# A change to a kernel

A Trainium2 kernel in Tile. Each change is traced through the code before it is run; then its result is given, and at the end why.

## The inputs

From the reference program:

~~~python
D_MODEL = 1024
BATCH = 1
SEQ = 256
DEPTH = 1
N_MEM = 256
HEAD_DIM = 64
N_GMLP_GROUPS = 6
N_FOX_HEADS = 6
N_MEM_HEADS = 4
D_GMLP = N_GMLP_GROUPS * HEAD_DIM
D_FOX = N_FOX_HEADS * HEAD_DIM
D_MEMQ = N_MEM_HEADS * HEAD_DIM
D_MIX = D_GMLP + D_FOX + D_MEMQ
D_IN = 2 * D_GMLP + 3 * D_FOX + N_FOX_HEADS + D_MEMQ
CHUNK = 128
Q_BLOCK = 128
D_FF = 4 * D_MODEL
RMS_EPS = 1e-6
NEG_INF = -1e30
N_META = 16
D_SSD = D_MODEL
D_CONF = D_MODEL
D_MIX_2 = D_SSD + D_CONF
SSD_HEADDIM = 64
SSD_HEADS = D_SSD // SSD_HEADDIM
SSD_GROUPS = 4
SSD_HPG = SSD_HEADS // SSD_GROUPS
SSD_STATE = 128
SSD_CONV = 4
SSD_CHUNK = 128
D_XBC = D_SSD + 2 * SSD_GROUPS * SSD_STATE
CONF_KERNEL = 31
D_IN_2 = D_SSD + D_XBC + SSD_HEADS + 2 * D_CONF
PEER_HEADS = 8
PEER_NKEYS = 128
PEER_EXPERTS = PEER_NKEYS * PEER_NKEYS
PEER_DKEY = 256
PEER_TOPK = 16
PEER_BLOCK = 256
EPS = 1e-5
_drawn_inputs = setup_inputs
def setup_inputs(seed=0):
    out = dict(first_inputs(seed))
    for name, value in second_inputs(seed + 1).items():
        if name != "x":
            out[name + "_2"] = value
    return out
def setup_inputs(seed=0):
    import zlib
    import numpy as np
    out = dict(_drawn_inputs(seed))
    spreads = {}
    factors = {'norm_mem': 6.666,
     'norm_mix_w_2': 4.013,
     'ssd_conv_b_2': 8.0,
     'ssd_D_2': 62.6,
     'ssd_norm_w_2': 15.317,
     'conf_conv_b_2': 8.0,
     'conf_ln_g_2': 23.21,
     'conf_ln_b_2': 44.579,
     'norm_ffn_w_2': 16.738,
     'norm_final_w_2': 8.099,
     'gmlp_v_norm': 5.36}
    for name, (base, spread) in spreads.items():
        noise = np.random.default_rng([zlib.crc32(name.encode()), seed]).standard_normal(out[name].shape)
        drawn = base * np.exp(spread * noise) if base else spread * noise
        out[name] = __import__('jax').numpy.asarray(drawn.astype(out[name].dtype))
    for name, factor in factors.items():
        out[name] = (out[name] * factor).astype(out[name].dtype)
    return out
~~~

## The kernel

This version passes the check below. Parts that the changes do not touch are left out, as marked.

~~~python
from contextlib import ExitStack
import concourse.bass as bass
import concourse.tile as tile
from concourse import mybir
from concourse._compat import with_exitstack
F32 = mybir.dt.float32
F32R = mybir.dt.float32r
I32 = mybir.dt.int32
U32 = mybir.dt.uint32
AF = mybir.ActivationFunctionType
OP = mybir.AluOpType
AX = mybir.AxisListType
PSUM = bass.MemoryType.PSUM
P = 128
T = 256
TM = 272
D = 1024
_COLS = [
    ("pre_mix", 8), ("post_mix", 8), ("pre_ffn", 8), ("post_ffn", 8), ("mem", 8), ("mix2", 8),
# ... lines 20 to 34 left out
NROW = _o
NCST = 5 * P + 8
BUDGET = dict(
    qk=1.5, kv=7.03, u=2.75, wo=2.51, diag=2.05,
    conf_c=0.995, xbc_c=1.4, conv=1.0,
    z=3.3, z_b=0.867, dt_wait=0.0575, ln_wait=6.66, wo2=3.32, wo2_b=5.58, gn_b=0.1,
    q=0.772, q_b=1.27, select=1.21, down=1.05,
)
FFN_WAIT, MIX_WAIT = 4.5, 5.5
# ... lines 44 to 50 stand in the diff
HOLD = 2
WARM = 6, 0, 5
# ... lines 53 to 58 stand in the diff
        self.gens = []
        self.width = width
        self.turn = 0
        self.debt = 0.0
    def add(self, gen):
        self.gens.append(gen)
    def run(self, budget):
        self.debt += budget
        blocked = 0
        while self.gens and self.debt > 0:
            n = min(self.width, len(self.gens))
            i = self.turn % n
            try:
                cost = next(self.gens[i])
            except StopIteration:
                self.gens.pop(i)
                continue
            self.turn = i + 1
            if cost is None:
                blocked += 1
                if blocked >= n:
                    break
            else:
                blocked = 0
                self.debt -= cost
        if not self.gens or blocked:
            self.debt = 0.0
    def drain(self):
        while self.gens:
            self.run(1e9)
        self.debt = 0.0
def queued(tc, gen):
    nc = tc.nc
    while True:
# ... lines 93 to 99 left out
        while traced[k] is not last:
            k -= 1
        for i in traced[k + 1:]:
            if i.engine in (mybir.EngineType.Activation, mybir.EngineType.DVE):
                prev = next((x for x in reversed(traced[:k + 1]) if x.engine == i.engine), None)
                if prev is not None:
                    tc.add_manual_dep(i, prev.name, mybir.DependencyInfo(
                        mybir.DependencyClass.NoSync, mybir.DependencyReason.DATA), reason="keep_in_program_order")
        yield cost
def together(*gens):
    gens = list(gens)
    while gens:
        blocked = 0
        for g in list(gens):
# ... lines 114 to 125 left out
def tile_two_blocks(ctx: ExitStack, tc: tile.TileContext, A, out):
    nc = tc.nc
    bg = Background()
    ch = Background(width=WIDTH)
    bge = Background()
    cpool = ctx.enter_context(tc.tile_pool(name="cpool", bufs=1))
# ... lines 132 to 140 left out
    iota = cst[:, 4 * P:5 * P]
    o5 = 5 * P
    inv1024, inv256 = cst[:, o5:o5 + 1], cst[:, o5 + 1:o5 + 2]
    eps1, eps2 = cst[:, o5 + 2:o5 + 3], cst[:, o5 + 3:o5 + 4]
# ... lines 145 to 148 left out
    rows = cpool.tile([P, NROW], F32, name="rows")
    def row(name):
        w = dict(_ROWS)[name]
        return rows[:, _ROW[name]:_ROW[name] + w]
    cnt = [0]
    hold = []
    def load_split(src, shape):
        cnt[0] += 1
        n = 1
        for s in shape[1:]:
            n *= s
        pat = {2: None, 3: "p (a b) -> p a b"}[len(shape)]
        def view(t):
            t = t[:, :n]
            return t if pat is None else t.rearrange(pat, a=shape[1])
# ... lines 164 to 167 left out
        with ExitStack() as es:
            if hold:
                for ins in hold.pop():
# ... lines 171 to 194 left out
    def proj_fm_k(src, ah, al, outs, first, last, chain, budget=0.0):
# ... lines 196 to 205 left out
        for j, (t0, n) in enumerate(tiles):
# ... lines 207 to 222 left out
        for j, (t0, n) in enumerate(tiles):
# ... lines 224 to 226 left out
    def fold(eng, parts, out=None, pin=False):
        a = parts[0] if out is None else out
        first = eng.tensor_add(a, parts[0], parts[1])
        if pin:
            tc.keep_in_program_order(first)
        for p in parts[2:]:
            eng.tensor_add(a, a, p)
        eng.tensor_add(a[:, 0, :], a[:, 0, :], a[:, 1, :])
        return a[:, 0, :]
    def quarters(t):
        return [t[:, 2 * i:2 * i + 2, :] for i in range(4)]
    def stats_steps(pool, src, name, dst, eps, got=None, tag="nsq2", bufs=3, where=None, wait=2.0):
# ... lines 239 to 254 left out
        if where:
            for j, o in enumerate(where[1]):
                nc.tensor.matmul(o, rc[:, j:j + 1].to_broadcast([P, P]), ident, start=True, stop=True,
                                 skip_group_check=True)
                nc.scalar.copy(dst[:, j * P:(j + 1) * P], o)
        else:
            pb = bank(f"pb_{name}")
            bcast_rows(pb, rc, TT)
            nc.scalar.copy(dst, pb[:, :T])
    def warm(where, n):
        for _ in range(n):
            pin(nc.tensor.matmul(where[:, T:T + P], ident, ident, start=True, stop=True, skip_group_check=True))
    def pin(ins):
        tc.keep_in_program_order(ins)
    def rstd_steps(pool, total_sq, eps, name, rb):
        st = bank(f"st_{name}")
        col_sum(st, TT, [total_sq], inv1024)
        rc = rsqrt_cols(pool, st[:, 0:2], P, 2, eps, name)
        yield rc
        pb = bank(f"pb_{name}")
        bcast_rows(pb, rc, TT)
        nc.scalar.copy(rb, pb[:, :T])
    def split_to(dh, dl, src, scale=None):
        if scale is None:
            nc.scalar.copy(dh, src)
            nc.vector.tensor_sub(dl, src, dh)
        else:
            nc.scalar.activation(dh, src, AF.Copy, scale=scale)
            nc.vector.scalar_tensor_tensor(dl, src, scale, dh, op0=OP.mult, op1=OP.subtract)
    def log1p_exp_neg_abs(pool, x, shape, name):
        def t(nm):
            return pool.tile(shape, F32, tag=f"lp_{nm}", name=f"lp_{nm}_{name}", bufs=1)
        a = t("a")
        nc.vector.scalar_tensor_tensor(a, x, -1.0, x, op0=OP.mult, op1=OP.max)
        e = t("e")
        nc.scalar.activation(e, a, AF.Exp, scale=-1.0)
# ... lines 291 to 293 left out
        nc.vector.reciprocal(d, d)
# ... lines 295 to 300 left out
        nc.vector.tensor_scalar(p, s2, 1.0 / 17.0, 1.0 / 15.0, op0=OP.mult, op1=OP.add)
# ... lines 302 to 306 left out
        nc.vector.scalar_tensor_tensor(r, p, 2.0, s, op0=OP.mult, op1=OP.mult)
# ... lines 308 to 314 left out
    resid = sres.enter_context(tc.tile_pool(name="resid", bufs=1))
    x2 = resid.tile([P, 8, T], F32, name="x2", tag="x2")
    s1 = ExitStack()
    xp = s1.enter_context(tc.tile_pool(name="xp", bufs=1))
    s1a = ExitStack()
    ap = s1a.enter_context(tc.tile_pool(name="ap", bufs=1))
    tp = s1a.enter_context(tc.tile_pool(name="tp", bufs=2))
# ... lines 322 to 325 left out
    for _ in range(START_WARM):
        pin(nc.tensor.matmul(wz[:, :P], zeros, zeros, start=True, stop=True, skip_group_check=True))
    NC0 = 16
    nc.scalar.dma_start(cols[:, :NC0], A["cols"][:, :NC0])
# ... lines 330 to 332 left out
    def fetch_x0(k):
        nc.sync.dma_start(x0[:, k, :], A["xT"][:, k, :])
    def split_x0(k):
        split_to(hh[:, k, :], hl[:, k, :], x0[:, k, :], col("pre_mix", k))
    m0 = xp.tile([P, 8, T], F32, name="m0", tag="x1")
    hh, hl = act_pair("h", T)
    sq = ap.tile([P, 8, T], F32, name="sq", tag="sq")
    mh = ap.tile([P, 8, T], F32R, name="mh")
    ml = ap.tile([P, 8, T], F32R, name="ml")
    def b2(r, n=2):
        return r.unsqueeze(1).to_broadcast([P, n, T])
# ... lines 344 to 347 left out
    for k in range(8):
        wh, wl = load_split(A["w_tm"][:, k, :], [P, 774])
# ... lines 350 to 352 left out
        for t in range(2):
            ts = slice(t * P, (t + 1) * P)
            for o, c in ((banks_a[t], slice(0, 512)), (banks_b[t][:, :262], slice(512, 774))):
                mm3(o, hh[:, k, ts], hl[:, k, ts], wh[:, c], wl[:, c], k == 0, k == 7)
        if k % 2:
            s = nc.scalar.activation(sq[:, k - 1:k + 1, :], x0[:, k - 1:k + 1, :], AF.Square)
            if k == 1:
                with tc.issue_after(s.ins):
# ... lines 361 to 375 stand in the diff
    for t in range(2):
        r = rc1[:, t:t + 1]
        nc.vector.scalar_tensor_tensor(gate[:, t, :], banks_b[t][:, 256:262], r, row("bforget"),
                                       op0=OP.mult, op1=OP.add)
        nc.scalar.activation(gv[:, t, :], banks_a[t][:, :384], AF.Copy, scale=r)
        nc.vector.tensor_scalar_mul(fv[:, t, 0:128], banks_a[t][:, 384:512], r)
        nc.vector.tensor_scalar_mul(fv[:, t, 128:384], banks_b[t][:, 0:256], r)
    done = set()
    def marked(gen, name):
        yield from gen
        done.add(name)
    def wait_for(*names):
        while not done.issuperset(names):
            ch.run(0.1)
    cc = ap.tile([P, 2, 6], F32, name="cc")
    R = ap.tile([P, 6, 384], F32, name="R")
    def forget_rows():
        lg = yield from log1p_exp_neg_abs(ap, gate, [P, 2, 6], "f")
        nlf = ap.tile([P, 2, 6], F32, name="nlf")
        nc.vector.scalar_tensor_tensor(nlf, gate, 0.0, lg, op0=OP.min, op1=OP.subtract)
# ... lines 396 to 402 left out
        for h in range(6):
            pr = bank(f"pr{h}")
            l0 = nlf[:, 0, h:h + 1].to_broadcast([P, P])
            l1 = nlf[:, 1, h:h + 1].to_broadcast([P, P])
            nc.tensor.matmul(pr[:, 0:P], l0, upper, start=True, stop=True, skip_group_check=True)
            nc.tensor.matmul(pr[:, P:2 * P], l0, ones, start=True, stop=False, skip_group_check=True)
            nc.tensor.matmul(pr[:, P:2 * P], l1, upper, start=False, stop=True, skip_group_check=True)
            c0, c1 = cc[:, 0, h:h + 1], cc[:, 1, h:h + 1]
            nc.vector.scalar_tensor_tensor(R[:, h, 0:128], pr[:, 0:128], c0, cmask, op0=OP.add, op1=OP.add)
            nc.vector.tensor_scalar_add(R[:, h, 128:256], pr[:, 0:128], c1)
            nc.vector.scalar_tensor_tensor(R[:, h, 256:384], pr[:, 128:256], c1, cmask, op0=OP.add, op1=OP.add)
            done.add(f"R{h}")
            yield 0.9
# ... lines 416 to 432 stand in the diff
    qk = ap.tile([P, 8, T], F32, name="qk")
    ch.add(queued(tc, forget_rows()))
    ch.add(marked(queued(tc, memory_split()), "mem"))
    ch.add(marked(queued(tc, memory_stats()), "mem_rms"))
    for g in range(2):
        bs, outs = pair_banks(4, f"qk{g}")
        proj_fm(A["w_fm"][:, :, g * 512:(g + 1) * 512], 8, 4, hh, hl, outs, chain=BUDGET["qk"])
# ... lines 440 to 446 left out
    def softmax_t(name, sc, widths, addend):
        S = tp.tile([P, 512], F32, tag="S", name=f"S_{name}", bufs=4)
        tot = sum(widths)
        if addend is not None:
            nc.vector.scalar_tensor_tensor(S[:, :tot], sc[:, :tot], 0.125, addend, op0=OP.mult, op1=OP.add)
        else:
            nc.vector.tensor_scalar_mul(S[:, :tot], sc[:, :tot], 0.125)
        spans = ((0, widths[0]), (widths[0], tot))
        mxs = tp.tile([P, 4], F32, tag="mxs", name=f"mxs_{name}", bufs=4)
        for t, (a, b) in enumerate(spans):
            nc.vector.reduce_max(mxs[:, t:t + 1], S[:, a:b], axis=AX.X, negate=True)
        yield 0.9
        for t, (a, b) in enumerate(spans):
            nc.scalar.activation(S[:, a:b], S[:, a:b], AF.Exp, bias=mxs[:, t:t + 1], accum_out=mxs[:, 2 + t:3 + t])
        yield 0.3
        nc.vector.reciprocal(mxs[:, 2:4], mxs[:, 2:4])
        for t, (a, b) in enumerate(spans):
            nc.vector.tensor_scalar_mul(S[:, a:b], S[:, a:b], mxs[:, 2 + t:3 + t])
        yield 0.6
# ... lines 466 to 475 stand in the diff
        for _ in range(n):
            nc.gpsimd.dma_start(G0z[:, zero_parts.pop(), :].rearrange("p (a n) -> p a n", a=8),
                                zg[:, h, :].unsqueeze(1).to_broadcast([P, 8, P]))
    pofs = {}
    def fox_head(h):
        hp, j = h // 2, h % 2
        pr = slice(64 * j, 64 * j + 64)
        while f"R{h}" not in done:
            yield None
        sc = bank(f"scf{h}")
        nc.tensor.matmul(sc[:, 0:P], qk[pr, hp, 0:P], qk[pr, 3 + hp, 0:P], start=True, stop=True,
                         skip_group_check=True)
        nc.tensor.matmul(sc[:, P:384], qk[pr, hp, P:T], qk[pr, 3 + hp, :], start=True, stop=True,
                         skip_group_check=True)
# ... lines 490 to 496 stand in the diff
        po = pofs[hp]
        nc.tensor.matmul(po[pr, 0:T], fv[:, 0, h * 64:h * 64 + 64], PT[:, 0:T], start=True, stop=False,
                         skip_group_check=True)
        nc.tensor.matmul(po[pr, P:T], fv[:, 1, h * 64:h * 64 + 64], PT[:, T:384], start=False, stop=True,
                         skip_group_check=True)
        yield 0.2
        split_to(oh[pr, 3 + hp, :], ol[pr, 3 + hp, :], po[pr, :T])
        yield 0.4
    for h in range(6):
        ch.add(marked(fox_head(h), f"f{h}"))
    gu = ap.tile([P, 3, T], F32, name="gu")
    bsb = ap.tile([P, 3, P], F32, name="bsb")
    for i in range(3):
        for j in range(2):
            pin(nc.gpsimd.dma_start(bsb[64 * j:64 * j + 64, i, :], A["bs"][2 * i + j:2 * i + j + 1, :].to_broadcast([64, P])))
    ws = ap.tile([P, 6, P], F32, name="ws")
    pin(nc.gpsimd.dma_start(ws, A["wsT"]))
    nc.gpsimd.affine_select(ws, ws, pattern=[[0, 6], [1, P]], compare_op=OP.is_ge, fill=0.0, base=0,
# ... lines 515 to 517 left out
    proj_fm(A["w_fm"][:, :, 1024:1408], 8, 3, hh, hl, outs, chain=BUDGET["u"])
# ... lines 519 to 522 left out
    def gmlp():
        nc.scalar.activation(gu, us, AF.Gelu_apprx_tanh)
        for t in range(2):
            nc.scalar.activation(gv[:, t, :], gv[:, t, :], AF.Gelu_apprx_tanh)
        yield 0.2
        vst = ap.tile([P, 2, 6], F32, name="vst")
        for t in range(2):
            v2 = tp.tile([P, 6, 64], F32, tag="v2", name=f"v2_{t}")
            g3 = gv[:, t, :].rearrange("p (g d) -> p g d", g=6)
            nc.vector.tensor_mul(v2, g3, g3)
            nc.vector.reduce_sum(vst[:, t, :], v2, axis=AX.X)
            yield 0.9
        nc.vector.tensor_scalar(vst, vst, 1.0 / 64.0, eps1, op0=OP.mult, op1=OP.add)
        vr = ap.tile([P, 2, 6], F32, name="vr")
        nc.gpsimd.tensor_tensor(vr.rearrange("p a b -> p (a b)"), vst.rearrange("p a b -> p (a b)"),
                                mhalf.to_broadcast([P, 12]), op=OP.pow)
        yield 0.2
        for t in range(2):
            g3 = gv[:, t, :].rearrange("p (g d) -> p g d", g=6)
            nc.vector.tensor_mul(g3, g3, vr[:, t, :].unsqueeze(2).to_broadcast([P, 6, 64]))
            yield 0.5
        for i in range(3):
            pm = bank(f"pm{i}")
            for j in range(2):
                g = 2 * i + j
                for c in range(2):
                    nc.tensor.matmul(pm[64 * j:64 * j + 64, c * P:(c + 1) * P], gv[:, c, g * 64:g * 64 + 64],
# ... lines 550 to 552 left out
            nc.vector.scalar_tensor_tensor(mx.rearrange("p (c t) -> p c t", c=2),
                                           pm[:, :T].rearrange("p (c t) -> p c t", c=2), col("vnorm", i),
                                           bsb[:, i, :].unsqueeze(1).to_broadcast([P, 2, P]), op0=OP.mult, op1=OP.add)
# ... lines 556 to 561 left out
    def mem_head(h):
        hp, j = h // 2, h % 2
        pr = slice(64 * j, 64 * j + 64)
        sc = bank(f"scm{h}")
        for t in range(2):
            nc.tensor.matmul(sc[:, t * T:(t + 1) * T], qk[pr, 6 + hp, t * P:(t + 1) * P], kmT[pr, hp, :],
                             start=True, stop=True, skip_group_check=True)
        yield 0.2
        yield from softmax_t(f"m{h}", sc, (T, T), None)
        PT = tp.tile([P, 512], F32, tag="PT", name=f"PTm{h}", bufs=3)
        PT = PT.rearrange("p (m t) -> p m t", m=2)
        zero_g(6 + h, 2, nc.scalar.copy(PT.rearrange("p m (t c) -> p t m c", t=2),
                                 sc.rearrange("p (t m c) -> p t m c", t=2, m=2)))
# ... lines 575 to 578 left out
        for m in range(2):
            nc.tensor.matmul(po[pr, :T], vm[:, m, h * 64:h * 64 + 64], PT[:, m, :], start=(m == 0), stop=(m == 1),
# ... lines 581 to 584 left out
    ch.add(marked(gmlp(), "g"))
    wait_for("mem")
    (bk,), ok = pair_banks(2, "km")
    (bv,), ov = pair_banks(2, "vm")
    for k0 in range(0, 8, 2):
        wh, wl = load_split(A["w_kv"][:, k0:k0 + 2, :], [P, 2, 512])
        for j in range(2):
            k = k0 + j
            for m in range(2):
                c = slice(m * P, (m + 1) * P)
                mm3(ok[m][0], wh[:, j, c], wl[:, j, c], mh[:, k, :], ml[:, k, :], k == 0 and m == 0, k == 7)
            for t in range(2):
                c = slice(t * P, (t + 1) * P)
                mm3(ov[t][0], mh[:, k, c], ml[:, k, c], wh[:, j, 256:512], wl[:, j, 256:512],
                    k == 0 and t == 0, k == 7)
        ch.run(BUDGET["kv"])
    wait_for("mem_rms")
    nc.vector.tensor_mul(kmT, bk, b2(rbm))
    for t in range(2):
        nc.vector.tensor_scalar_mul(vm[:, t, :], bv[:, t, :], rcm[0][:, t:t + 1])
    for h in range(4):
        ch.add(marked(mem_head(h), f"m{h}"))
    bs, outs = pair_banks(8, "wo")
    needs = {0: ["g"], 1: ["g"], 2: ["g"], 3: ["f0", "f1"], 4: ["f2", "f3"], 5: ["f4", "f5"], 6: ["m0", "m1"], 7: ["m2", "m3"]}
# ... lines 609 to 702 left out
    for g in range(9):
        if g < 8:
            bs, outs = pair_banks(4, f"ff1_{g}")
            if g == 0:
                pb = outs2[5][0]
                ch.add(stats_steps(fp, x1, "ffn", rbf, eps1, where=(outs2[7][0], [pb[:, 0:P], pb[:, P:T]]), wait=FFN_WAIT))
# ... lines 709 to 729 left out
    bg.drain()
# ... lines 731 to 765 left out
    def conf_group(g):
        bs = [bank(f"cf{g}_{i}") for i in range(4)]
        if g == 0:
            ch.add(stats_steps(bt, x2, "mix2", rb2[:, NM:], eps2, tag="csq", bufs=2, wait=MIX_WAIT,
                               where=(bs[0][:, TM:TM + 2], [bs[1][:, TM:TM + P], bs[2][:, TM:TM + P]])))
        proj_fm(A["w_conf"][:, :, g * 512:(g + 1) * 512], 8, 4, uh, ul, [(b[:, :TM], True) for b in bs],
                chain=BUDGET["conf_c"], pe=BUDGET["conv"])
# ... lines 773 to 797 left out
    CH = [(0, NM), (NM, P), (NM + P, P)]
# ... lines 799 to 803 left out
    def steps():
        yield BUDGET["dt_wait"]
        pd = bank("pd")
        for c, (t0, n) in enumerate(CH):
# ... lines 808 to 849 left out
    def layer_norm():
        csum = lt.tile([P, 2, T], F32, tag="zr", name="csum", bufs=2)
        tot = fold(nc.vector, quarters(cacc), csum, pin=True)
        yield BUDGET["ln_wait"]
# ... lines 854 to 896 left out
    def states():
        for c, (t0, n) in enumerate(CH):
# ... lines 899 to 904 left out
            for q in range(2):
# ... lines 906 to 909 left out
                hs = slice(8 * q, 8 * q + 8)
# ... lines 911 to 934 left out
    def scan_group(g):
        py = bank(f"py{g}").rearrange("p (m t) -> p m t", m=2)
        for c in (1, 2):
            t0 = CH[c][0]
# ... lines 939 to 1019 left out
    ready = dict(x=0, z=0, gn=0, ln=0, states=0)
    def ssd():
# ... lines 1022 to 1024 left out
        yield from states()
        ready["states"] = 1
        yield from together(scan_group(0), scan_group(1))
        yield from together(scan_group(2), scan_group(3), norm(0))
        yield from norm(1)
    def norm(q):
        while ready["z"] < 2 * q + 2:
            yield None
        yield from group_norm(q)
        ready["gn"] = q + 1
    chain = ssd()
    wo2 = None
    wsteps = [x for x in ORDER.split() if x[0] == "w"]
    for step in ORDER.split():
# ... lines 1039 to 1041 left out
        elif kind == "d":
            dt_proj()
            ch.add(chain)
        elif kind == "x":
            xbc_group(g)
            ready["x"] += 1
        elif kind == "z":
            z_group(g)
            ready["z"] += 1
        elif kind == "P":
# ... lines 1052 to 1061 left out
            ready["x"] += 1
        elif kind == "L":
            bge.drain()
            och = bp.tile([P, 8, T], F32R, name="och", tag="h0")
            ch.add(layer_norm())
        elif kind == "w":
            while ready["gn"] < 1 + g // 4 if g < 8 else ready["ln"] < g - 7:
                ch.run(0.1)
                bg.run(BUDGET["gn_b"])
# ... lines 1071 to 1073 left out
            oh, ol = (och, ready["ocl"]) if g >= 8 else pairs[g // 4]
            i = g - 8 if g >= 8 else g % 4
            proj_fm_k(A["w_out2"][:, g, :], oh[:, i, :], ol[:, i, :], outs, step == wsteps[0], step == wsteps[-1],
                      BUDGET["wo2"], BUDGET["wo2_b"])
# ... lines 1078 to 1082 left out
    p1 = sp.enter_context(tc.tile_pool(name="p1", bufs=1))
    scr = p1.tile([P, (P - NA) * T], F32, tag="at1", name="scr")
# ... lines 1085 to 1089 left out
    for i, b in enumerate(bs):
        pin(nc.vector.tensor_add(x3[:, 2 * i:2 * i + 2, :], b, x2[:, 2 * i:2 * i + 2, :]))
# ... lines 1092 to 1095 left out
    def scaled():
        for k in range(8):
            u = qt.tile([P, T], F32, tag="un", name=f"un{k}")
            nc.vector.scalar_tensor_tensor(u, x3[:, k, :], col("ffn2", k), rbx, op0=OP.mult, op1=OP.mult)
# ... lines 1100 to 1102 left out
    def carve(n, shape, dtype=F32):
# ... lines 1104 to 1107 left out
        if len(shape) == 2:
            v = v.rearrange("p (a b) -> p a b", a=shape[0])
        elif len(shape) == 3:
            v = v.rearrange("p (a b c) -> p a b c", a=shape[0], b=shape[1])
        return v
    sc = [carve(2048, (16, P)) for _ in range(2)]
    V = carve(256, (8, 2, 16))
    Ix = carve(256, (8, 2, 16), U32)
    ts = carve(128, (8, 16))
    pos = carve(128, (8, 16), U32)
    ab = carve(256, (2, 8, 16), U32)
    abf = carve(256, (2, 8, 16))
    If = carve(256, (8, 2, 16))
    sl = carve(384, (3, P))
    zs = carve(8, (8,))
    tk = [carve(128, (P,)) for _ in range(2)]
    e0 = off[0]
    cands = [carve(256, (16, 16)) for _ in range(2)]
    tk2 = [carve(256, (256,)) for _ in range(2)]
    off[0] = e0
    eq = carve(1024, (4, 16, 16))
    def top16(vals, idx, src, tmp):
        pin(nc.vector.max(vals[:, 0:8], src))
        nc.vector.max_index(idx[:, 0:8], vals[:, 0:8], src)
        yield 0.5
        pin(nc.vector.match_replace(tmp, vals[:, 0:8], src, -3.0e38))
        nc.vector.max(vals[:, 8:16], tmp)
        yield 0.5
# ... lines 1136 to 1199 stand in the diff
    bg.add(select(0))
    got = []
    ch.add(stats_steps(qp, x3, "ffn2", rbx, eps2, got))
    for g in range(4):
        bs, outs = pair_banks(4, f"q{g}")
        proj_fm(A["w_q"][:, :, g * 512:(g + 1) * 512], 8, 4, xuh, xul, outs, chain=BUDGET["q"], budget=BUDGET["q_b"])
        if g == 0:
            ch.drain()
            rcx, = got
            ch.add(scaled())
        qT = qt.tile([P, 4, T], F32, tag="qT", name=f"qT{g}")
        for i, b in enumerate(bs):
            nc.scalar.copy(qT[:, 2 * i:2 * i + 2, :], b)
        for t in range(2):
# ... lines 1214 to 1217 left out
            nc.scalar.activation(sc[t][:, 4 * g:4 * g + 4, :], ps.rearrange("p (a b) -> p a b", a=4), AF.Copy,
                                 scale=rcx[:, t:t + 1])
        ready["q"] = g + 1
# ... lines 1221 to 1224 left out
            nc.tensor.matmul(acc[t][k // 4][:, (k % 4) * P:(k % 4 + 1) * P], x3[:, k, t * P:(t + 1) * P], ident,
                             start=(k % 4 == 0), stop=False, skip_group_check=True)
    sq1.close()
    small = resid.tile([P, 8 * T], F32, name="small", tag="x2")
    jt = small[:, 0:3 * T].rearrange("p (i t) -> p i t", i=3)
    idx = small[:, 7 * T:7 * T + P].bitcast(U32)
    gates0 = small[:, 7 * T + P:8 * T]
    tokc = resid.tile([P, 1], F32, name="tokc", tag="tokc")
# ... lines 1233 to 1244 stand in the diff
            if x < y:
                yield x, y, t[:, x - lo:y - lo, :]
    NB = 4
# ... lines 1248 to 1255 stand in the diff
                c = t0 + i
                nc.vector.tensor_scalar(og[:, i, :], iota, jt[:, 0, c:c + 1], jt[:, 2, c:c + 1], op0=OP.is_equal, op1=OP.mult)
                nc.scalar.activation(oh[:, i, :], iota, AF.Abs, scale=-1.0, bias=jt[:, 1, c:c + 1])
            nc.scalar.activation(oh, oh, AF.Relu, scale=-1.0, bias=1.0)
            yield 1.1
            pg = bank(f"pg{b}").rearrange("p (t i) -> p t i", t=NB)
            for i in range(NB):
                nc.tensor.matmul(pg[:, i, :], oh[:, i, :], og[:, i, :], start=True, stop=True, skip_group_check=True)
            n = state["rows"]
            for a, e, r in at_rows(0, n):
                r = r[:, :, t0:t0 + NB]
                nc.vector.tensor_mul(r, r, pg.rearrange("p t i -> p i t")[:, a:e, :])
            for a, e, r in at_rows(n, P):
                r = r[:, :, t0:t0 + NB]
                nc.scalar.copy(r, pg.rearrange("p t i -> p i t")[:, a:e, :])
            state["toks"] = t0 + NB
            yield 0.5
# ... lines 1273 to 1292 stand in the diff
            pin(nc.scalar.copy(ah, r))
            pin(nc.vector.tensor_sub(al, r, ah))
        else:
            split_to(ah, al, r)
        up_rows[i] = (ah, al)
# ... lines 1298 to 1304 stand in the diff
        S = bank(f"S{i}").rearrange("p (a t) -> p a t", a=2)
        for e in range(2):
# ... lines 1307 to 1326 stand in the diff
    nc.sync.dma_start(nf, A["nfin"].to_broadcast([P, D]))
    res = act.tile([P, 2, D], F32, tag="actl", name="res")
    late = []
    up = gp
    for i in range(P):
        if i == NA:
            sat.close()
            up = sp.enter_context(tc.tile_pool(name="up", bufs=4))
        if i == NB:
            pin(nc.scalar.activation(first, first, AF.Sqrt))
# ... lines 1337 to 1339 left out
        wh, wl = load_split(A["wu"][i], [P, D])
        def products(t, fs, i=i, ah=ah, al=al, wh=wh, wl=wl):
            c = slice(t * P, (t + 1) * P)
# ... lines 1343 to 1347 left out
        if i >= P - LAST:
            late.append(products)
        else:
            products(1, (0, 1))
    for f in range(2):
        for p in late:
            p(1, (f,))
    fs = resid.tile([P, 8], F32, name="fs", tag="fs")
    for t in range(2):
        ss = [fs[:, 4 * t + f:4 * t + f + 1] for f in range(2)]
        v = fs[:, 4 * t + 2:4 * t + 3]
        for f in range(2):
            c = slice(f * 512, (f + 1) * 512)
            pin(nc.scalar.activation(res[:, t, c], acc[t][f], AF.Square, accum_out=ss[f]))
            if f == 0:
                pin(nc.vector.tensor_mul(res[:, t, c], acc[t][f], nf[:, c]))
                pin(nc.vector.tensor_scalar(ss[0], ss[0], 1.0 / D, eps2, op0=OP.mult, op1=OP.add))
        pin(nc.scalar.activation(v, ss[1], AF.Sqrt, bias=ss[0], scale=1.0 / D))
        pin(nc.vector.reciprocal(v, v))
        pin(nc.vector.scalar_tensor_tensor(res[:, t, c], acc[t][1], v, nf[:, c], op0=OP.mult, op1=OP.mult))
        pin(nc.scalar.activation(res[:, t, 0:512], res[:, t, 0:512], AF.Copy, scale=v))
        for f in range(2):
            c = slice(f * 512, (f + 1) * 512)
# ... lines 1371 to 1374 left out
def _arrays(inputs):
# ... lines 1376 to 1380 left out
    def fm(x):
        return cc(x.reshape(-1, P, x.shape[-1]).transpose(1, 0, 2))
# ... lines 1383 to 1386 left out
    r["memT"] = fm(a("mem")[0].T)
    r["metaT"] = fm(a("meta_tokens_2").T)
    cols = {
        "pre_mix": colv(a("norm_pre_mix")[0]), "post_mix": colv(a("norm_post_mix")[0]),
        "pre_ffn": colv(a("norm_pre_ffn")[0]), "post_ffn": colv(a("norm_post_ffn")[0]),
        "mem": colv(a("norm_mem")[0]), "mix2": colv(a("norm_mix_w_2")[0]),
# ... lines 1393 to 1400 left out
    r["rows"] = cc(np.concatenate([a("b_forget")[0], a("ssd_dt_bias_2")[0], a("ssd_A_log_2")[0]])[None])
# ... lines 1402 to 1405 left out
    u, v, q, k, f, gt, mq = np.split(w, np.cumsum([384] * 5 + [6]), axis=1)
    r["w_fm"] = fm(np.concatenate([q, k, mq, u], 1))
    r["w_tm"] = fm(np.concatenate([v, f, gt], 1))
# ... lines 1409 to 1412 left out
    z, xbc, dt, ca, cg = np.split(a("w_in_2")[0], np.cumsum([1024, 2048, 16, 1024]), axis=1)
# ... lines 1414 to 1431 left out
def kernel(**inputs):
    import concourse.bacc as _bacc
    import concourse.tile as _tile
    from concourse import mybir as _mybir
    from concourse.bass_utils import run_bass_kernel_spmd as _run
# ... lines 1437 to 1446 left out
~~~

## The check

Each version is built for the chip and then run in the instruction-level simulator with its race detector on. The run must end, and the outputs must be finite and agree with the reference within bounds. A version can fail by a data race, a semaphore race, a deadlock, NaN or inf, wrong values, a read of memory that it has not written, or a refusal by the build. The simulator fills memory that was never written with NaN and refuses most reads of bytes that still belong to an earlier tile. Tile gives a tile its slot at its first write; tiles of one tag take their slots in the order in which the code first writes them, while other ready work may be reordered; a deadlock over slots is found when the kernel is built. The race detector takes semaphore waits and drains, with what follows from them, as order. Queue order serves between TensorE's matmuls and transposes, except in the row-tile case below; on another engine it does not order a compute instruction's write after an earlier compute instruction's read, whatever the distance. It also counts as data races, when nothing orders them, two engines on one PSUM bank and 32-partition quadrant, reads included; two matmuls from different row tiles of one tiling mode into one bank and quadrant; and two Pool instructions in which different Q7 cores both read or both write the same 16 partitions, the cores being counted from each operand's start partition. A wait on an engine's compute instruction covers its earlier compute instructions. Most reads of SBUF or PSUM bytes last written under another tensor's name are refused, padding included.

## Change 1, to the kernel above

~~~diff
--- before.py
+++ after.py
@@ -44,7 +44,6 @@
 ORDER = ("c0 c1 d0 c2 c3 x0 x1 P0 L0 x2 x3 z0 z1 z2 z3 "
          "w8 w9 w10 w11 w12 w13 w14 w15 w0 w1 w2 w3 w4 w5 w6 w7")
 KORDER = [3, 4, 5, 0, 1, 2, 6, 7]
-LD = 5
 START_WARM = 14
 PRIO = 400
 SPRIO = 400
@@ -53,6 +52,7 @@
 ROOTS = "pm", "ffn", "pf"
 WIDTH = 6
 LAST = 3
+NT = 160
 UP_EARLY = 2
 class Background:
     def __init__(self, width=1):
@@ -361,15 +361,14 @@
                     nc.scalar.dma_start(cols[:, NC0:], A["cols"][:, NC0:])
                     nc.scalar.dma_start(cst, A["cst"])
                     nc.scalar.dma_start(rows, A["rows"].to_broadcast([P, NROW]))
+            if k > 1:
+                pin(nc.gpsimd.tensor_add(sq[:, 0:2, :], sq[:, 0:2, :], sq[:, k - 1:k + 1, :]))
         if k == 7:
-            xsum = fold(nc.gpsimd, quarters(sq))
-        if k == 7:
+            nc.gpsimd.tensor_add(sq[:, 0, :], sq[:, 0, :], sq[:, 1, :])
+            xsum = sq[:, 0, :]
             rb1 = ap.tile([P, T], F32, name="rb1")
             x0_steps = rstd_steps(ap, xsum, eps1, "x0", rb1)
             rc1 = next(x0_steps)
-        if k == LD:
-            for j in range(4):
-                nc.sync.dma_start(m0[:, 2 * j:2 * j + 2, :], A["memT"][:, 2 * j:2 * j + 2, :])
     gv = ap.tile([P, 2, 384], F32, name="gv")
     fv = ap.tile([P, 2, 384], F32, name="fv")
     gate = ap.tile([P, 2, 6], F32, name="gate")
@@ -416,17 +415,27 @@
     ea = resid.tile([P, 16], F32, name="ea")
     nc.scalar.activation(ea, row("alog"), AF.Exp)
     def memory_split():
+        for j in range(4):
+            nc.sync.dma_start(m0[:, 2 * j:2 * j + 2, :], A["memT"][:, 2 * j:2 * j + 2, :])
+            if j % 2:
+                yield 1.5
         for k in range(8):
             split_to(mh[:, k, :], ml[:, k, :], m0[:, k, :], col("mem", k))
             yield 0.4
     rbm = ap.tile([P, T], F32, name="rbm")
     rcm = []
     def memory_stats():
+        while "mem" not in done:
+            yield None
         for i in range(4):
             nc.scalar.activation(sq[:, 2 * i:2 * i + 2, :], m0[:, 2 * i:2 * i + 2, :], AF.Square)
             yield 0.4
-        steps = rstd_steps(ap, fold(nc.gpsimd, quarters(sq)), eps1, "mem", rbm)
-        yield 4.0
+            if i:
+                nc.vector.tensor_add(sq[:, 0:2, :], sq[:, 0:2, :], sq[:, 2 * i:2 * i + 2, :])
+                yield 0.7
+        nc.vector.tensor_add(sq[:, 0, :], sq[:, 0, :], sq[:, 1, :])
+        yield 1.0
+        steps = rstd_steps(ap, sq[:, 0, :], eps1, "mem", rbm)
         rcm.append(next(steps))
         yield 2.0
         yield from steps
@@ -466,10 +475,10 @@
         for i in range(tot // P):
             nc.tensor.transpose(sc[:, i * P:(i + 1) * P], S[:, i * P:(i + 1) * P], ident)
         yield 0.3
-    G0 = tc.dram_tile([P * P * P, 1], F32, name="G0")
-    G0z = G0.rearrange("(p c n) o -> p c (n o)", p=P, c=16)
+    G0 = tc.dram_tile([P * P * NT, 1], F32, name="G0")
+    G0z = G0.rearrange("(p n) o -> p (n o)", p=P).rearrange("p (c n) -> p c n", n=8 * P)
     zg = ap.tile([P, 10, P], F32, name="zg")
-    zero_parts = list(range(16))
+    zero_parts = list(range(G0z.shape[1]))
     def zero_g(h, n, after):
         with tc.issue_after(after.ins):
             nc.scalar.copy(zg[:, h, :], zeros)
@@ -490,7 +499,7 @@
         yield 0.2
         yield from softmax_t(f"f{h}", sc, (P, T), R[:, h, :])
         PT = tp.tile([P, 512], F32, tag="PT", name=f"PTf{h}", bufs=3)
-        zero_g(h, 2 if h < 2 else 1, nc.scalar.copy(PT[:, :384], sc[:, :384]))
+        zero_g(h, 2, nc.scalar.copy(PT[:, :384], sc[:, :384]))
         yield 0.3
         if hp not in pofs:
             pofs[hp] = bank(f"pof{hp}")
@@ -1136,64 +1145,96 @@
         nc.vector.max_index(idx[:, 8:16], vals[:, 8:16], tmp)
         yield 0.25
     ready = dict(q=0)
-    def scatter(sl):
-        e, gv = idx.bitcast(F32), gates0
-        nc.vector.scalar_tensor_tensor(e, sl[:, 0, :], float(P), sl[:, 1, :], op0=OP.mult, op1=OP.add)
-        nc.vector.tensor_scalar(idx, e, float(P), tokc, op0=OP.mult, op1=OP.add)
-        nc.vector.tensor_copy(gv, sl[:, 2, :])
-        for h in range(8):
+    def scatter(sl, q):
+        hs = slice(64 * q, 64 * q + 64)
+        e = idx.bitcast(F32)
+        nc.vector.scalar_tensor_tensor(e[:, hs], sl[:, 0, hs], float(P), sl[:, 1, hs], op0=OP.mult, op1=OP.add)
+        nc.vector.tensor_scalar(idx[:, hs], e[:, hs], float(NT), tokc, op0=OP.mult, op1=OP.add)
+        nc.vector.tensor_copy(gates0[:, hs], sl[:, 2, hs])
+        for h in range(4 * q, 4 * q + 4):
             key = f"head{h}"
             for j in range(16):
                 c = 16 * h + j
                 s = nc.gpsimd.indirect_dma_start(
                     out=G0, out_offset=bass.IndirectOffsetOnAxis(ap=idx[:, c:c + 1], axis=0),
-                    in_=gv[:, c:c + 1], in_offset=None, compute_op=OP.add)
+                    in_=gates0[:, c:c + 1], in_offset=None, compute_op=OP.add)
                 tc.declare_no_dep(s.ins, group=key, reason="the experts of a head differ")
                 tc.add_to_no_dep_group(key, s.ins)
+    NG = (NT - P) // 8
+    def scatter_late():
+        v, r = late_v, late_r
+        e = v[:, :, 0, :]
+        def eights(x):
+            return x.rearrange("p (a g) -> p a g", a=8)
+        nc.vector.scalar_tensor_tensor(e, eights(jt[:, 0, P:NT]), float(P), eights(jt[:, 1, P:NT]), op0=OP.mult, op1=OP.add)
+        nc.vector.tensor_scalar(e, e, float(NT), float(P), op0=OP.mult, op1=OP.add)
+        nc.vector.tensor_add(e.bitcast(U32), e, eights(iota[:, 0:NT - P]))
+        nc.vector.tensor_copy(v[:, :, 1, :], eights(jt[:, 2, P:NT]))
+        nc.gpsimd.dma_start(G1, v.rearrange("p a c g -> p (a c g)"))
+        g1 = G1.rearrange("(h j) (a n) -> a j h n", h=8, a=8)
+        for a in range(8):
+            nc.gpsimd.dma_start(r[16 * a:16 * a + 16].rearrange("p h c g -> p h (c g)"), g1[a])
+        chain = {}
+        for h in range(8):
+            for g in range(NG):
+                s = nc.gpsimd.indirect_dma_start(
+                    out=G0, out_offset=bass.IndirectOffsetOnAxis(ap=r[:, h, 0, g:g + 1].bitcast(U32), axis=0),
+                    in_=r[:, h, 1, g:g + 1], in_offset=None, compute_op=OP.add)
+                for key in [f"head{i}" for i in range(8)] + [f"late{i}" for i in range(NG) if i != g]:
+                    tc.declare_no_dep(s.ins, group=key, reason="other tokens")
+                tc.add_to_no_dep_group(f"late{g}", s.ins)
+                if g in chain:
+                    tc.add_manual_dep(s.ins, chain[g].ins.name, mybir.DependencyInfo(
+                        mybir.DependencyClass.Sync, mybir.DependencyReason.DATA), reason="the same tokens")
+                chain[g] = s
     def select(t):
-        for h in range(8):
-            while ready["q"] < h // 2 + 1:
-                yield None
+        for q in range(2):
+            hq = slice(4 * q, 4 * q + 4)
+            for h in range(4 * q, 4 * q + 4):
+                while ready["q"] < h // 2 + 1:
+                    yield None
+                for s in range(2):
+                    yield from top16(V[:, h, s, :], Ix[:, h, s, :], sc[t][:, 2 * h + s, :], tk[s])
+                cand = cands[h % 2]
+                pin(nc.vector.tensor_add(cand, V[:, h, 0, :].unsqueeze(2).to_broadcast([P, 16, 16]),
+                                         V[:, h, 1, :].unsqueeze(1).to_broadcast([P, 16, 16])))
+                yield 0.4
+                yield from top16(ts[:, h, :], pos[:, h, :], cand.rearrange("p a b -> p (a b)"), tk2[h % 2])
+            pin(nc.vector.tensor_scalar(ab[:, 0, hq], pos[:, hq], 4, None, op0=OP.logical_shift_right))
+            nc.vector.tensor_scalar(ab[:, 1, hq], pos[:, hq], 15, None, op0=OP.bitwise_and)
+            nc.vector.tensor_copy(abf[:, :, hq], ab[:, :, hq])
+            nc.vector.tensor_copy(If[:, hq], Ix[:, hq])
+            yield 1.0
             for s in range(2):
-                yield from top16(V[:, h, s, :], Ix[:, h, s, :], sc[t][:, 2 * h + s, :], tk[s])
-            cand = cands[h % 2]
-            pin(nc.vector.tensor_add(cand, V[:, h, 0, :].unsqueeze(2).to_broadcast([P, 16, 16]),
-                                 V[:, h, 1, :].unsqueeze(1).to_broadcast([P, 16, 16])))
-            yield 0.4
-            yield from top16(ts[:, h, :], pos[:, h, :], cand.rearrange("p a b -> p (a b)"), tk2[h % 2])
-        while ready["q"] < 8:
-            yield None
-        pin(nc.vector.tensor_scalar(ab[:, 0], pos, 4, None, op0=OP.logical_shift_right))
-        nc.vector.tensor_scalar(ab[:, 1], pos, 15, None, op0=OP.bitwise_and)
-        nc.vector.tensor_copy(abf, ab)
-        nc.vector.tensor_copy(If, Ix)
-        yield 1.0
-        for s in range(2):
-            for q in range(2):
-                hs = slice(4 * q, 4 * q + 4)
                 e3 = eq.rearrange("p h j a -> p (h j) a")
-                pin(nc.vector.tensor_tensor(e3, abf[:, s, hs].rearrange("p h j -> p (h j)").unsqueeze(2).to_broadcast([P, 64, 16]),
-                                        iota[:, 0:16].unsqueeze(1).to_broadcast([P, 64, 16]), op=OP.is_equal))
+                pin(nc.vector.tensor_tensor(e3, abf[:, s, hq].rearrange("p h j -> p (h j)").unsqueeze(2).to_broadcast([P, 64, 16]),
+                                            iota[:, 0:16].unsqueeze(1).to_broadcast([P, 64, 16]), op=OP.is_equal))
                 yield 1.2
                 for h in range(4):
                     pin(nc.vector.tensor_mul(eq[:, h], eq[:, h], If[:, 4 * q + h, s, :].unsqueeze(1).to_broadcast([P, 16, 16])))
                     yield 0.4
                 pin(nc.vector.reduce_sum(sl[:, s, 64 * q:64 * q + 64], e3, axis=AX.X))
                 yield 1.2
-        g3 = sl[:, 2, :].rearrange("p (h j) -> p h j", h=8)
-        nc.vector.tensor_sub(g3, ts, ts[:, :, 0:1].to_broadcast([P, 8, 16]))
-        nc.scalar.activation(g3, g3, AF.Exp)
-        nc.vector.reduce_sum(zs, g3, axis=AX.X)
-        nc.vector.reciprocal(zs, zs)
-        nc.vector.tensor_mul(g3, g3, zs.unsqueeze(2).to_broadcast([P, 8, 16]))
-        yield 0.8
+            g3 = sl[:, 2, :].rearrange("p (h j) -> p h j", h=8)[:, hq]
+            nc.vector.tensor_sub(g3, ts[:, hq], ts[:, hq, 0:1].to_broadcast([P, 4, 16]))
+            nc.scalar.activation(g3, g3, AF.Exp)
+            yield 0.6
+            z = zs[:, hq]
+            nc.vector.reduce_sum(z, g3, axis=AX.X)
+            nc.vector.reciprocal(z, z)
+            nc.vector.tensor_mul(g3, g3, z.unsqueeze(2).to_broadcast([P, 4, 16]))
+            yield 0.6
+            if t == 0:
+                while ready["q"] < 8:
+                    yield None
+                scatter(sl, q)
         if t == 0:
-            scatter(sl)
             return
         pj = bank(f"pj{t}")
         for i in range(3):
             nc.tensor.transpose(pj[:, i * P:(i + 1) * P], sl[:, i, :], ident)
         nc.scalar.copy(jt[:, :, t * P:(t + 1) * P], pj[:, :384].rearrange("p (i c) -> p i c", i=3))
+        scatter_late()
         yield 0.2
     skT = qp.tile([P, 16, P], F32, name="skT")
     nc.sync.dma_start(skT, A["skT"])
@@ -1233,12 +1274,15 @@
     nc.vector.tensor_mul(idx.bitcast(F32), ident, iota)
     nc.vector.reduce_sum(tokc, idx.bitcast(F32), axis=AX.X)
     ready["q"] = 8
-    stage = [small[:, 3 * T + i * 512:3 * T + (i + 1) * 512] for i in range(2)]
+    stage = [small[:, 3 * T + i * T:3 * T + (i + 1) * T] for i in range(2)]
+    late_v = small[:, 5 * T:5 * T + 2 * (NT - P)].rearrange("p (a c g) -> p a c g", a=8, c=2)
+    late_r = small[:, 6 * T:6 * T + 2 * (NT - P)].rearrange("p (h c g) -> p h c g", h=8, c=2)
+    G1 = tc.dram_tile([P, 2 * (NT - P)], F32, name="G1")
     sat = ExitStack()
     atp = sat.enter_context(tc.tile_pool(name="atp", bufs=1))
     AT0 = atp.tile([P, NA, T], F32, name="AT0")
     parts = [(0, NA, AT0)]
-    state = dict(rows=0, toks=P)
+    state = dict(rows=0, toks=NT)
     def at_rows(a, b):
         for lo, hi, t in parts:
             x, y = max(a, lo), min(b, hi)
@@ -1248,8 +1292,8 @@
     def gates():
         t = p1.tile([P, P - NA, T], F32, tag="at1", name="AT1")
         parts.append((NA, P, t))
-        for b in range(P // NB):
-            t0 = P + b * NB
+        for b in range((T - NT) // NB):
+            t0 = NT + b * NB
             oh = gp.tile([P, NB, P], F32, tag="oh", name=f"oh{b}")
             og = gp.tile([P, NB, P], F32, tag="og", name=f"og{b}")
             for i in range(NB):
@@ -1273,20 +1317,25 @@
     bg.add(select(1))
     bg.add(gates())
     G0r = G0.rearrange("(i j t) o -> j i (t o)", i=P, j=P)
-    ga = p1.tile([P, 2, P], F32, name="ga")
-    gts = {0: jt[:, :, 0:P], 3: small[:, 7 * T:8 * T].rearrange("p (a t) -> p a t", a=2), 5: ga}
-    for i in range(7, P, 4):
-        s = 512 * ((i - 7) // 4 % 2)
-        gts[i] = small[:, s:s + 512].rearrange("p (a t) -> p a t", a=4)
+    GF = 6
+    ga = p1.tile([P, 1, NT], F32, name="ga")
+    gts = {0: jt[:, :, 0:NT], 5: ga}
+    for i in (3, 4):
+        o = {3: 7 * T, 4: 6 * T}[i]
+        gts[i] = small[:, o:o + NT].unsqueeze(1)
+    for i in range(GF, P, 4):
+        s = 0 if (i - GF) // 4 % 2 else 3 * T
+        gts[i] = small[:, s:s + 4 * NT].rearrange("p (a t) -> p a t", a=4)
+    assert 4 * NT <= 3 * T
     up_rows = {}
     def up_row(i, up):
         (_, _, r), = list(at_rows(i, i + 1))
         r = r[:, 0, :]
         n = max(x for x in gts if x <= i)
         gt = gts[n][:, :min(P - n, gts[n].shape[1]), :]
-        if i == n and i >= 7:
+        if i == n and i >= GF:
             pin(nc.sync.dma_start(gt, G0r[:, i:i + gt.shape[1], :]))
-        pin(nc.vector.tensor_mul(r[:, :P], r[:, :P], gt[:, i - n, :]))
+        pin(nc.vector.tensor_mul(r[:, :NT], r[:, :NT], gt[:, i - n, :]))
         ah = up.tile([P, T], F32R, tag="oh", name=f"ah{i}")
         al = up.tile([P, T], F32R, tag="og", name=f"al{i}")
         if i < UP_EARLY:
@@ -1298,7 +1347,7 @@
     for i in range(0, P, 2):
         if i == P - 2:
             bg.drain()
-            for n in (0, 3, 5):
+            for n in (0, 3, 4, 5):
                 nc.gpsimd.dma_start(gts[n], G0r[:, n:n + gts[n].shape[1], :])
             for j in range(UP_EARLY):
                 up_row(j, gp)
@@ -1307,20 +1356,20 @@
             wh, wl = load_split(A["wd"][i + e], [P, 8, P])
             for k in range(8):
                 mm3(S[:, e, :], wh[:, k, :], wl[:, k, :], xth[:, k, :], xtl[:, k, :], k == 0 and e == 0, k == 7)
-            bg.run(BUDGET["select"] if state["toks"] == P else BUDGET["down"])
+            bg.run(BUDGET["select"] if state["toks"] == NT else BUDGET["down"])
         n = state["toks"]
         rs = list(at_rows(i, i + 2)) if len(parts) > 1 or i < NA else []
         assert len(rs) == 1
         r = rs[0][2]
-        if n == P:
+        if n == NT:
             nc.scalar.activation(r, S, AF.Gelu)
         else:
-            nc.scalar.activation(r[:, :, :P], S[:, :, :P], AF.Gelu)
+            nc.scalar.activation(r[:, :, :NT], S[:, :, :NT], AF.Gelu)
             if n < T:
                 nc.scalar.activation(r[:, :, n:], S[:, :, n:], AF.Gelu)
-            g = stage[(i // 2) % 2].rearrange("p (a t) -> p a t", a=2)
-            nc.scalar.activation(g[:, :, P:n], S[:, :, P:n], AF.Gelu)
-            nc.vector.tensor_mul(r[:, :, P:n], r[:, :, P:n], g[:, :, P:n])
+            g = stage[(i // 2) % 2].rearrange("p (a t) -> p a t", a=2)[:, :, :n - NT]
+            nc.scalar.activation(g, S[:, :, NT:n], AF.Gelu)
+            nc.vector.tensor_mul(r[:, :, NT:n], r[:, :, NT:n], g)
         state["rows"] = i + 2
     bg.drain()
     nf = act.tile([P, D], F32, tag="acth", name="nf")
~~~

### Trace

1. The hunks in order.
- `LD` removed, `NT = 160` added.
- The x0 sum of squares becomes a running `nc.gpsimd.tensor_add` into `sq[:, 0:2, :]`. The `m0` load leaves the loop.
- The `m0` load moves into `memory_split`. `memory_stats` waits for "mem" and folds on VectorE.
- `G0` grows to P·P·160. `zero_parts` follows `G0z.shape[1]`. `fox_head` always zeroes 2 parts.
- `scatter` works per half `q`. `scatter_late` is new, with `late_v`, `late_r`, `G1`. `select` is split by `q`.
- Views of `small`: `stage` shrinks, `late_v` at 5T, `late_r` at 6T. `toks` starts at NT.
- `gates` starts at token 160. `gts` is laid out anew, GF = 6. The Gelu step uses NT.

2. The x0 fold. At k=1 the square fills `sq[:, 0:2]`. At k=3, 5, 7 `sq[:, 2:4]`, `[4:6]`, `[6:8]` are added. Then row 1 is added to row 0. All eight rows count once. Each operand starts at partition 0, so each Q7 core stays on its own 16 partitions.

3. Memory chain. `memory_split` is wrapped in `marked(..., "mem")`, so `done` gets "mem" after the eight splits. `memory_stats` yields `None` until then, and `wait_for("mem")` keeps running `ch`. Squares i=0..3 and adds for i=1..3 give the full sum. `m0` is written by its DMA before either reader is traced.

4. Zeroing of `G0`. Each partition row holds 128·160 = 20480 elements, and 20480/1024 = 20 parts. Six fox heads × 2 plus four memory heads × 2 = 20 pops. Old count: 2+2+1+1+1+1+8 = 16, matching the old constant. All of `G0` is written.

5. `scatter(sl, q)`. The index is (i·128+j)·160 + tokc. The maximum is 16383·160+127 = 2,621,407, below 2^24 and inside `G0`. `G0r` as `(i j t)` gives t = 160. `while ready["q"] < 8` precedes the call, so `idx`, `gates0` and `tokc` exist. Half q=0 rewrites `idx[:, 0:64]` after `tokc` was reduced from it, a dependency on one tile. `eq` aliases `cands` and `tk2` in `scr`: q=1 rewrites `cands` after the last `reduce_sum` of `e3` for q=0, in trace order on the same tile.

6. Layout of `small` (2048 columns): `jt` 0..767, `stage` 768..1279, `late_v` 1280..1343, `late_r` 1536..1599, `idx` 1792..1919, `gates0` 1920..2047. `stage` needs 2×(n−160) ≤ 192 of its 256 columns. The views do not overlap while live.

7. `scatter_late` arithmetic. `select(1)` has just written `jt[:, :, 128:256]`, so columns 128:160 are written. NG = 4. `eights` gives token offset a·4+g, and `iota[:, 0:32]` is laid out the same way. The index is e·160+128+offset. The last add reads fp32 and writes a U32 view in place with equal addresses, exact below 2^24. `scatter` already converts this way into `idx`.

8. The relayout. `G1[p, (a c g)]` has p = 16h+j. `g1[a]` is `[j, h, n]` with n = (c g) = 8. It lands in `r[16a+j, h, c, g]`, 16 partitions × 64 columns. The eight DMAs fill all 128 partitions. The write of `G1` and its reads are accesses to one DRAM tile, with no dependency declared away. The bit patterns move as F32 with no cast.

9. Are indices unique within one late scatter? DMA (h, g) carries 8 tokens (a) × 16 experts of head h (j). Tokens differ across a, and the top-16 experts of one head differ across j. No index repeats.

10. Are the accumulating DMAs ordered where they share bytes? The Trainium skill, "DMA: Bandwidth & Descriptors", states that an accumulate beside another write of the same bytes loses data unless the earlier semaphore is awaited. Tokens 128+4a+g are disjoint from the head groups (tokens 0..127) and from other g. The same g across heads keeps its tracked dependency and has the manual edge as well. The argument order `add_manual_dep(s.ins, chain[g].ins.name, ...)` is later-then-earlier, as in `queued`, so no cycle forms.

11. Does skipping the head groups drop the order against the zeroing? The first late DMA (h=0, g=0) declares no dependency on the groups `head0`..`head7`. The zeroing DMAs belong to no group, so the declaration does not name them. Independently, the late indices come from `x3`, far downstream of the first block. How Tile's access history treats a writer behind a skipped one is not printed, and this point stays a risk.

12. Does the later read of `G0r` wait for all scatters? `nc.gpsimd.dma_start(gts[n], G0r[...])` declares nothing away, and the last writers are `head7` and the four `late` chains. The unchanged design already needs a reader to wait on all 16 mutually independent `head7` DMAs, which the tracked history must hold. The four late groups add to that set.

13. `gts`. `gts[0] = jt[:, :, 0:160]`, rows 0..2, is loaded after `bg.drain()`, which ends all `jt` readers in trace order. `gts[3]` is 1792..1951, over `idx` and part of `gates0`. `gts[4]` is 1536..1695, over `late_r`. Both overwrite what the indirect DMAs read. The no-dependency groups hold only scatter instructions, so these writes wait for those reads. `ga` is `[P, 1, 160]` for row 5.

14. Prefetch ring. i=6 gives s = 768, range 768..1407. i=10 gives s = 0, range 0..639. i=126 has (120//4)%2 = 0, s = 768, with `min(P - n, 4)` = 2 rows. The load for i=6 is traced in `up_row(6)`, after the last `stage` use at i=126 of the down loop; the early calls cover only the first `UP_EARLY` = 2 rows. The load for i=10 overwrites `jt` after rows 0..2 were read. Neither range reaches 1536.

15. Gelu and gate. `gates` runs b = 0..23, t0 = 160..252. With n = 160 the whole row gets Gelu. Otherwise `r[:, :, NT:n]` holds gates copied by `at_rows(n, P)` and is multiplied by `g`. Tokens below 160 get their gate in `up_row`. Every token is gated once. The assertion `len(rs) == 1` needs `gates` started before row NA; the value of NA is in lines left out. The wait for `ready["q"] == 8` no longer precedes the index work.

16. Weighing. No certain fault appears: counts, indices and views agree. The riskiest new access is the chain of accumulating late scatters into `G0`, closed for equal tokens by the `Sync` edge to `chain[g]` and for the rest by disjoint token columns. The order against the zeroing in step 11 is the possible race. The forecast is a pass.

Verdict before the run: it passes the check (chance of passing: 66 in 100).

### Result

The version passed the check.

## Why change 1 passed

A near version failed with a data race:

~~~text
RaceCondition: Single-core race (core 0)
READ(G0_627) without proper synchronization with prior op WRITE(G0_627) that updates DMASW3_49 to 416, but this READ only waited on DMASW3_49 >= 400. Both are SDMA packets (numbered per (queue, engine) ring, over the whole run, in the order their producers registered them): prior is packet #203 on SWDGE queue 0 (qPoolDynamic) engine 11; current is packet #207 on SWDGE queue 0 (qPoolDynamic) engine 10: different SDMA engines of one queue, and nothing but a waited semaphore orders packets across engines. Remedy: wait the earlier DMA's semaphore before issuing the later one, or keep every packet  [cut]
[cut]
~~~

From that version to this one:

~~~diff
--- before.py
+++ after.py
@@ -1175,4 +1175,5 @@
         for a in range(8):
             nc.gpsimd.dma_start(r[16 * a:16 * a + 16].rearrange("p h c g -> p h (c g)"), g1[a])
+        chain = {}
         for h in range(8):
             for g in range(NG):
@@ -1183,4 +1184,8 @@
                     tc.declare_no_dep(s.ins, group=key, reason="other tokens")
                 tc.add_to_no_dep_group(f"late{g}", s.ins)
+                if g in chain:
+                    tc.add_manual_dep(s.ins, chain[g].ins.name, mybir.DependencyInfo(
+                        mybir.DependencyClass.Sync, mybir.DependencyReason.DATA), reason="the same tokens")
+                chain[g] = s
     def select(t):
         for q in range(2):
~~~

The exposed place is `scatter_late`: 8 × 4 = 32 accumulating DMAs into `G0`. DMA (h, g) covers tokens 128+4a+g. Two heads with the same g share tokens and can pick the same expert, so they can add into the same element.

The rule comes from the Trainium skill, "DMA: Bandwidth & Descriptors": an accumulate reads its destination and writes it later, a write landing in between is lost, and a wait on the earlier DMA's semaphore orders the two. The message agrees.

The near version lacks `chain` and the `tc.add_manual_dep(s.ins, chain[g].ins.name, ...)` edge of class `Sync`. Its `READ(G0_627)` waited for `DMASW3_49 >= 400`, while the prior write raises it to 416, one DMA's 16 short. The message names no source lines. The pair is likely (h−1, g) and (h, g): packets #203 and #207 lie NG = 4 apart, though they are counted on different rings.

The `declare_no_dep` lines stand in both versions. With them, Tile's own tracking did not supply this order; the reason is not printed. The 7 × 4 = 28 manual edges supply it, and other pairs touch disjoint tokens. A chip run: not run.

The trace in hindsight. Steps 10 and 16 decided it, naming the `Sync` edge to `chain[g]`. Step 10 is false in "The same g across heads keeps its tracked dependency and has the manual edge as well": without that edge the near version raced on `G0`, its wait at 400 against 416, so the edge is needed and not a spare.

Step 12 rested on a guess about Tile's access history, and step 15 on `NA`, whose value is left out. The assertion of step 15 held when the kernel was built; the result settles step 12 for the simulator only. It does the same for the doubt of step 11, the order against the zeroing: those lines stand in the passing version and no race was reported.

To carry over. When accumulating DMAs into one tensor are interleaved across several no-dependency groups, list the pairs that can hit the same element and find the semaphore wait or drain, or what follows from them, that orders each pair. Leaving a group out of `declare_no_dep` does not show that the order survives.
